# A change to a kernel

A Trainium2 kernel in raw Bass. Each change is traced through the code before it is run; then its result is given, and at the end why.

## The inputs

From the reference program:

~~~python
D_MODEL = 2048
BATCH = 1
SEQ = 256
DEPTH = 2
N_EVEN = (DEPTH + 1) // 2
N_ODD = DEPTH // 2
GLA_HEADS = 4
GLA_DK = 128
GLA_DV = 256
GLA_GATE_RANK = 16
GLA_TAU = 16.0
GLA_CHUNK = 64
DIL_PAIRS = ((128, 1), (512, 4), (2048, 16))
DIL_GROUPS = len(DIL_PAIRS)
DIL_HEADS = 4
DIL_HEAD_DIM = 128
DIL_BLOCK = 128
MLSTM_HEADS = 4
MLSTM_DQK = 128
MLSTM_DV = 256
MLSTM_CONV = 4
MLSTM_CHUNK = 64
MLA_HEADS = 8
MLA_Q_RANK = 512
MLA_KV_RANK = 512
MLA_NOPE = 128
MLA_ROPE = 64
MLA_DV = 128
ROPE_THETA = 10000.0
ATTN_BLOCK = 128
FFN_HIDDEN = -((-8 * D_MODEL) // (3 * 256)) * 256
DEEPNORM_ALPHA = (2.0 * DEPTH) ** 0.25
DEEPNORM_BETA = (8.0 * DEPTH) ** -0.25
GLA_QK_W = GLA_HEADS * GLA_DK
GLA_V_W = GLA_HEADS * GLA_DV
DIL_W = DIL_GROUPS * DIL_HEADS * DIL_HEAD_DIM
EVEN_SPLITS = (GLA_QK_W, GLA_QK_W, GLA_V_W, GLA_GATE_RANK, GLA_V_W, DIL_W, DIL_W, DIL_W)
EVEN_IN = sum(EVEN_SPLITS)
EVEN_OUT = GLA_V_W + DIL_HEADS * DIL_HEAD_DIM
MQK_W = MLSTM_HEADS * MLSTM_DQK
def setup_inputs(seed=0):
    out = dict(first_inputs(seed))
    for name, value in second_inputs(seed + 1).items():
        if name != "x":
            out[name + "_2"] = value
    return out
def setup_inputs(seed=0):
    import zlib
    import numpy as np
    out = dict(_drawn_inputs(seed))
    spreads = {}
    factors = {'even_gla_bg': 6.011,
     'even_gla_norm_g': 8.0,
     'odd_conv_b': 8.0,
     'odd_mlstm_bi': 64.0,
     'odd_mlstm_norm_g': 111.268,
     'odd_mla_qnorm_g': 8.0,
     'odd_mla_kvnorm_g': 8.0,
     'ssm_lam_re_2': 200.0,
     'ssm_lam_im_2': 36.944,
     'ssm_log_dt_2': 42.504,
     'ssm_b_re_2': 51.008,
     'ssm_b_im_2': 51.752,
     'ssm_c_re_2': 50.016,
     'ssm_c_im_2': 51.064,
     'b_glu_2': 2.671,
     'na_rpb_2': 2.883}
    for name, (base, spread) in spreads.items():
        noise = np.random.default_rng([zlib.crc32(name.encode()), seed]).standard_normal(out[name].shape)
        drawn = base * np.exp(spread * noise) if base else spread * noise
        out[name] = __import__('jax').numpy.asarray(drawn.astype(out[name].dtype))
    for name, factor in factors.items():
        out[name] = (out[name] * factor).astype(out[name].dtype)
    return out
~~~

## The kernel

This version passes the check below. Parts that the changes do not touch are left out, as marked.

~~~python
from collections import Counter
from contextlib import ExitStack, contextmanager
import math
import numpy as np
import concourse.bass as bass
from concourse import mybir
F32 = mybir.dt.float32
F32R = mybir.dt.float32r
I32 = mybir.dt.int32
ACT = mybir.ActivationFunctionType
ALU = mybir.AluOpType
AX_X = mybir.AxisListType.X
P = 128
TOK = 256
TT = TOK // P
D = 2048
KT_D = D // P
BLK = 512
# ... lines 19 to 21 left out
CHUNK = 64
# ... lines 23 to 36 left out
class Count:
# ... lines 38 to 40 left out
        self.per = {}
        self.end = 0
        self.base = 0
        self.side = None
# ... lines 45 to 47 left out
    def stage(self, side):
        self.base, self.side = self.n["unit"], side
        self.base_block = self.n["block"] + 4
    def beside(self):
        if self.side is not None:
            self.side(self.n["unit"] - self.base - 1)
    def until(self, unit):
        return self.now("unit", unit - self.n["unit"])
    def freed(self, block):
        v = block // 2 + 1
        return v if self.i is None else v + self.i * (self.per["block"] // 2)
# ... lines 59 to 75 left out
def units_of(kts, cols):
    most = max(1, UNIT // cols)
    n = -(-kts // most)
    size = -(-kts // n)
    return [(k, min(size, kts - k)) for k in range(0, kts, size)]
def build(nc, A, out, upto=99):
    ctx = ExitStack()
    base = -(-nc.sbuf_base // 64) * 64
# ... lines 84 to 93 left out
    SCR = 20480
    aT_hi = at("act_hi", SCR, [P, KT_D, TOK], F32R)
    aT_lo = at("act_lo", SCR + 4096, [P, KT_D, TOK], F32R)
    hT_hi = at("hid_hi", SCR + 8192, [P, 8, TOK], F32R)
    hT_lo = at("hid_lo", SCR + 10240, [P, 8, TOK], F32R)
# ... lines 99 to 104 left out
    def scr(off, shape, dt=F32):
        n_view[0] += 1
        assert off + int(np.prod(shape[1:])) <= 12288
        return at(f"scratch_{n_view[0]}", SCR + off, shape, dt)
# ... lines 109 to 117 left out
    lo_ready = sem("lo_ready")
    w_used = sem("w_used")
    acc_free = [sem("acc_free0"), sem("acc_free1")]
    turned = sem("turned")
# ... lines 122 to 136 left out
    def unit_load(sp, c, src, cols):
# ... lines 138 to 140 left out
        if u >= RAW_SLOTS:
            sp.wait_ge(lo_ready, c.now("unit", 1 - RAW_SLOTS))
# ... lines 143 to 149 left out
    def unit_hi(act, c, size):
        u = c.n["unit"]
        act.wait_ge(landed[u % RAW_SLOTS], c.now("unit", RAW_SLOTS, RAW_SLOTS, 16))
        if u >= SPLIT_SLOTS:
            act.wait_ge(w_used, c.now("unit", 1 - SPLIT_SLOTS))
        nc.scalar.copy(w_hi[:, u % SPLIT_SLOTS, :size], raw[:, u % RAW_SLOTS, :size]).then_inc(hi_ready, 1)
        c.n["unit"] += 1
    def unit_lo(dve, c, size):
        u = c.n["unit"]
        dve.wait_ge(hi_ready, c.now("unit", 1))
# ... lines 160 to 162 left out
    def block_split(one, eng, c, kts, cols, between=None):
        us = units_of(kts, cols)
        for j, (_, nk) in enumerate(us):
            if between is not None and j == (len(us) + 1) // 2:
                between()
                between = None
            one(eng, c, nk * cols)
            c.beside()
        c.end = c.n["unit"]
        c.n["block"] += 1
        if between is not None:
            between()
    def block_mm(pe, c, kts, cols, hi, lo, k0=0, stands=None):
        b = c.n["block"]
        pair = b % 2
        if b >= 2:
            pe.wait_ge(acc_free[pair], c.freed(b - 2))
        for k, nk in units_of(kts, cols):
            s = c.n["unit"] % SPLIT_SLOTS
            if stands is not None:
                stands(k // 2)
            pe.wait_ge(lo_ready, c.now("unit", 1))
            for j in range(nk):
                wh = w_hi[:, s, j * cols:(j + 1) * cols]
                wl = w_lo[:, s, j * cols:(j + 1) * cols]
                for m in range(TT):
                    ah = hi[:, k0 + k + j, m * P:(m + 1) * P]
                    al = lo[:, k0 + k + j, m * P:(m + 1) * P]
                    o = psum[:, 2 * pair + m, :cols]
                    nc.tensor.matmul(o, ah, wh, start=(k + j == 0), stop=False)
                    nc.tensor.matmul(o, ah, wl, start=False, stop=False)
                    last = nc.tensor.matmul(o, al, wh, start=False, stop=(k + j == kts - 1))
            last.then_inc(w_used, 1)
            c.n["unit"] += 1
            c.beside()
        c.n["block"] += 1
    def evac_at(eng, c, e, block, do):
        eng.wait_ge(w_used, c.base + e + 1)
# ... lines 201 to 203 left out
        last.then_inc(acc_free[pair], 1)
    def narrow_mm(pe, c, cols):
        pair = c.n["block"] % 2
        pe.wait_ge(acc_free[pair], c.freed(c.n["block"] - 2))
        o = psum[:cols, 2 * pair, :TOK]
        for k, nk in units_of(KT_D, cols):
            s = c.n["unit"] % SPLIT_SLOTS
            pe.wait_ge(lo_ready, c.now("unit", 1))
# ... lines 212 to 221 left out
    def evac(eng, c, end, block, dst, do):
        eng.wait_ge(w_used, c.until(end))
# ... lines 224 to 226 left out
        last.then_inc(acc_free[pair], 1)
# ... lines 228 to 238 left out
    def turn_take_hi(act, c, dst):
        act.wait_ge(turned, c.now("turn", 1))
        t = c.n["turn"]
        nc.scalar.copy(dst, psum[:, 4 + t % 2, :]).then_inc(turn_hi, 1)
        c.n["turn"] += 1
        c.n["split_turn"] += 1
    def turn_take_lo(dve, c, dst, hi):
        dve.wait_ge(turn_hi, c.now("split_turn", 1))
        t = c.n["turn"]
        nc.vector.tensor_tensor(dst, psum[:, 4 + t % 2, :], hi.bitcast(F32), ALU.subtract).then_inc(turn_free[t % 2], 1)
        c.n["turn"] += 1
        c.n["split_turn"] += 1
    def gained_hi(act, c, k, gain, hi=aT_hi):
        act.wait_ge(turned, c.now("turn", 1))
        t = c.n["turn"]
        for j in range(2):
            last = nc.scalar.activation(hi[:, k + j, :], psum[:, 4 + t % 2, j * TOK:(j + 1) * TOK], ACT.Copy,
                                        scale=gain[:, j:j + 1])
# ... lines 257 to 259 left out
    def gained_lo(dve, c, k, gain, hi=aT_hi, lo=aT_lo):
# ... lines 261 to 281 left out
    def take_act_hi(act, c, hi, kts, k0=0):
        for k in range(0, kts, 2):
            turn_take_hi(act, c, hi[:, k0 + k:k0 + k + 2, :].rearrange("p k t -> p (k t)"))
    def take_act_lo(dve, c, hi, lo, kts, k0=0):
        for k in range(0, kts, 2):
            turn_take_lo(dve, c, lo[:, k0 + k:k0 + k + 2, :].rearrange("p k t -> p (k t)"),
                         hi[:, k0 + k:k0 + k + 2, :].rearrange("p k t -> p (k t)"))
    LEAD = KT_D // 2
    LEAD_EARLY = 2
    def lead_early(one, eng, c):
        for _ in range(LEAD_EARLY):
            one(eng, c, UNIT)
    def lead_split(one, eng, c, take, prepare=None):
        if prepare is not None:
            prepare(0)
            prepare(1)
        for u in range(LEAD):
            if prepare is not None and u in (2, 4):
# ... lines 300 to 304 left out
        c.end = c.n["unit"]
        c.n["block"] += 1
    def lead_hi(act, c, gain=None, also=None):
        def take(k):
            if gain is None:
                turn_take_hi(act, c, aT_hi[:, k, :].rearrange("p k t -> p (k t)"))
            else:
                gained_hi(act, c, k.start, gain[:, k])
            if also is not None:
                also(k.start // 2)
        lead_split(unit_hi, act, c, take)
    def lead_lo(dve, c, prepare, gain=None):
        def take(k):
            if gain is None:
                turn_take_lo(dve, c, aT_lo[:, k, :].rearrange("p k t -> p (k t)"), aT_hi[:, k, :].rearrange("p k t -> p (k t)"))
            else:
                gained_lo(dve, c, k.start, gain[:, k])
        lead_split(unit_lo, dve, c, take, prepare)
    def second_block(c, e):
        first = c.base_block
        if e < 72 - 8:
            return first + (e + 16) // 8
        return first + 10 + (e - 64) // 2
    def second_stage(eng, c, one):
        block_split(one, eng, c, KT_D, BLK)
        block_split(one, eng, c, KT_D, BLK)
        for _ in range(8):
            block_split(one, eng, c, KT_D, BLK)
        for _ in range(17):
            block_split(one, eng, c, 4, BLK)
        c.side = None
    def lead_mm(pe, c, src, stands):
# ... lines 337 to 344 left out
        if b >= 2:
            pe.wait_ge(acc_free[pair], c.freed(b - 2))
        for u in range(LEAD):
# ... lines 348 to 350 left out
            pe.wait_ge(lo_ready, c.now("unit", 1))
            s = c.n["unit"] % SPLIT_SLOTS
            for j in range(2):
                wh, wl = (w[:, s, j * BLK:(j + 1) * BLK] for w in (w_hi, w_lo))
                for m in range(TT):
                    ah, al = (a[:, 2 * u + j, m * P:(m + 1) * P] for a in (aT_hi, aT_lo))
# ... lines 357 to 361 left out
            c.n["unit"] += 1
# ... lines 363 to 385 left out
    ln_vec = [[big(o, [P, D]), big(o + D, [P, D])] for o in (12544, 10784, 10912, 10240)]
# ... lines 387 to 417 left out
    def block_at(c, e):
        return c.base_block + sum(e >= end for end in c.ends)
    def mixer_stage(c, side, ends):
        c.stage(side)
        c.base -= LEAD
        c.base_block = c.n["block"] - 1
        c.ends = ends
    def taken(eng, c, e):
        b = block_at(c, e)
        eng.wait_ge(acc_free[b % 2], c.freed(b))
    def mixer_splits(one, eng, c, blocks):
        for kts, cols in blocks:
            block_split(one, eng, c, kts, cols)
# ... lines 431 to 497 left out
    def latent_item(i):
        h, m = i // 2, i % 2
        q, nk, r = slice(m * P, (m + 1) * P), P * (m + 1), slice(64 * (h % 2), 64 * (h % 2) + 64)
        return {"i": i, "n": 8 + i, "sc": l_sc, "pt": l_pt, "stat": l_stat, "cols": nk,
                "pairs": [(lqT[:, h, q], lkT[:, h, :nk]), (lqrT[r, h // 2, q], lkrT[r, :nk])],
                "add": mla_mask[:, 128:256] if m == 0 else mla_mask[:, :], "scale": 192 ** -0.5,
# ... lines 504 to 515 left out
    vs = [big(13312, [P, TT, BLK]), big(6144, [P, TT, BLK]), mv]
    acc = [big(o, [P, TT, BLK]) for o in (11264, 12288, 13312, 5120)]
    acc_last = big(4096, [P, TT, BLK])
    zeros = big(6144, [P, 256])
    y_ssm = big(14336, [P, TT, BLK])
    t_glu = big(15360, [P, TT, BLK])
    mix_post = big(16384, [P, D])
    b_glu = big(18432, [P, 512])
    mlp_post = big(2048, [P, D])
    dump = scr(0, [P, TT, D])
    GJ = 32
    T4 = 4
    NCH = TOK // T4
    par = big(19456, [P, 22, GJ])
    bst = big(2048, [P, 2, 6144])[:, :, 0:2048].rearrange("p r (n s e) -> p r n s e", s=T4, e=16)
    braw = big(4096, [P, 2, GJ, 16])
    bbar = big(5120, [P, 2, GJ, 16])
    coef = [big(o, [P, 2, GJ, 16]) for o in (4096, 10240)]
    part_a = big(6144, [P, 2, GJ, 16])
# ... lines 535 to 542 left out
    ux = scr(8192, [NCH, GJ, T4, 16])
    hs = scr(8192, [P, NCH, 2, GJ])
# ... lines 545 to 562 left out
    acc_y = big(4096, [P, TT, D])
    SEC_COLS = [3072, 0, 1024, 2048, 512, 1536, 2560, 3584]
    def sec_item(i):
        g, h, m = i // 8, i % 8 // 2, i % 2
        q = slice(m * P, (m + 1) * P)
        return {"i": i, "n": 24 + i, "sc": n_sc, "pt": n_pt, "stat": n_stat, "cols": TOK,
                "pairs": [(qT[g][:, h, q], kT[g][:, h, :])], "add": bias[:, i % 4, :] if g < 2 else zeros[:], "scale": 1.0,
# ... lines 570 to 594 left out
    def item_act(act, c, it):
        i, n, cols = it["i"], it["n"], it["cols"]
        least, total, _ = item_stat(it)
        def exp():
            act.wait_ge(att_scaled, n + 1)
            of = it["sc"][:, i % 2, :cols]
            nc.scalar.activation(of, of, ACT.Exp, bias=least, scale=-1.0, accum_out=total).then_inc(att_exped, 1)
# ... lines 602 to 606 left out
    def item_dve(dve, c, it):
        i, n, cols = it["i"], it["n"], it["cols"]
        least, total, inv = item_stat(it)
        def scale():
# ... lines 611 to 613 left out
            nc.vector.tensor_tensor_reduce(it["sc"][:, i % 2, :cols], psum[:, 6, 0:cols], it["add"], -it["scale"], 3e38,
# ... lines 615 to 618 left out
            nc.vector.tensor_scalar(it["out"], psum[:, 7, 0:P], inv, None, ALU.mult).then_inc(att_done, 1)
        return scale, finish
    def sec_starts(v):
        return {**{31 + i: i for i in range(8)}, **{54 + i: 8 + i for i in range(8)}, **{68 + i: 16 + i for i in range(8)}}.get(v)
    def ffn(which):
        if which < 2:
# ... lines 625 to 631 stand in the diff
    def fused(E, link, out, in0, scalar, in1, op0, op1, tmp):
        if tmp is None:
            return E.scalar_tensor_tensor(out=out, in0=in0, scalar=scalar, in1=in1, op0=op0, op1=op1)
        link(E.tensor_scalar(tmp, in0, scalar, None, op0))
        return E.tensor_tensor(out, tmp, in1, op1)
    def turns_of(E, link, ang_, whole, turn_, tmp=None):
# ... lines 638 to 648 left out
    def ssm_tables(pool, pc):
# ... lines 650 to 680 left out
        first, second = slice(0, 64), slice(64, 128)
        pool.wait_ge(ready("ssm_b"), 16 * 8)
        src = braw
        for k in range(T4):
            dst = coef[k % 2] if k else bbar
            times(dst, src, 0 if k else 2, 1 if k else 4, (ALU.subtract, ALU.add))
            for ri in range(2):
                G.tensor_copy(bst[first, ri, :, T4 - 1 - k, :], dst[first, ri, :, :])
# ... lines 689 to 694 left out
        for k in range(T4):
            dst = coef[k % 2]
            times(dst, src, 0, 1, (ALU.add, ALU.subtract))
            for ri in range(2):
                G.tensor_copy(cout[first, ri, :, k, :], dst[first, ri, :, :])
# ... lines 700 to 703 left out
    block = ctx.enter_context(nc.Block())
    @block.sync
    def _(sp):
        c = Count()
        def hidden(which):
            w1, w2, n, cols, kts = ffn(which)
            def step(ch, first=False):
                for col in cols(ch):
                    block_load(sp, c, w1, 0, KT_D, col, BLK)
                if not first:
                    for j in range(4):
                        block_load(sp, c, w2, (ch - 1) * kts * P, kts, j * BLK, BLK)
            step(0, True)
            step(1)
            at_ch = 2
            for trips in loops_of(which, n):
                if at_ch > 2:
                    step(at_ch)
                    at_ch += 1
# ... lines 723 to 728 stand in the diff
        for k, nk in units_of(KT_D, BLK):
            if k % 4 == 0:
                for m in range(TT):
                    col = slice(k * P, (k + 4) * P)
                    sp.dma_start(x[:, m, col], A["x"][0, m * P:(m + 1) * P, col]).then_inc(ready(f"x_in{k // 4}"), 16)
# ... lines 734 to 738 left out
        for row, kts in ((0, 8), (1024, 4)):
# ... lines 740 to 758 left out
        if upto >= 5:
            block_load(sp, c, A["w_mem_kv_2"][0], 0, KT_D, 0, BLK)
            block_load(sp, c, A["w_mem_kv_2"][0], 0, KT_D, BLK, BLK)
            def beside_loads(u):
# ... lines 763 to 769 left out
                if i is not None:
# ... lines 771 to 773 left out
            c.stage(beside_loads)
# ... lines 775 to 784 left out
            c.stage(None)
# ... lines 786 to 794 left out
    def _(pool):
# ... lines 796 to 802 left out
        for dst, src in ((wg2[:], A["even_gla_wg2"][0]), (gla_bg[:], A["l_gla_bg"]), (restart[:], A["c_restart"]),
                         (chunk_pred[:], A["c_chunk_pred"]), (dil_mask[:], A["c_dil_mask"])):
# ... lines 805 to 807 left out
        def vectors(n, which, layer):
            name = f"vec{n}"
            spread(ln_vec[n][0][:], A[f"{which}_g"][layer:layer + 1, :]).then_inc(ready(name), 16)
            spread(ln_vec[n][1][:], A[f"{which}_b"][layer:layer + 1, :]).then_inc(ready(name), 16)
# ... lines 812 to 890 left out
    def _(act):
# ... lines 892 to 894 left out
        def blocks_only(n, kts):
            for _ in range(n):
                block_split(unit_hi, act, c, kts, BLK)
        def layer_norm(n):
            if upto > n:
                lead_early(unit_hi, act, c)
# ... lines 901 to 904 left out
        def square_quarter(src, q, away=dump):
            for m in range(TT):
                col = slice(q * BLK, (q + 1) * BLK)
                last = A_(away[:, m, col], src[:, m, col], ACT.Square, accum_out=sumsq[:, 4 * m + q:4 * m + q + 1])
            last.then_inc(ready("squared"), 1)
        def row_rms(k):
            act.wait_ge(ready("square_sum"), k)
            root(rms[:, 0:2], rms[:, 2:4], eps6, 1 / D).then_inc(ready("row_rms"), 1)
# ... lines 913 to 940 left out
        def root(dst, src, eps_, scale=1.0):
            return A_(dst, src, ACT.Sqrt, bias=eps_, scale=scale)
        def squares(src, dst, away=None):
# ... lines 944 to 946 left out
            away = psum[:, 6 + k % 2, :] if away is None else away[:, k % 2, :]
# ... lines 948 to 954 left out
        def odd_act(u):
# ... lines 956 to 972 left out
            if e == 17:
                act.wait_ge(w_used, c.base + 18)
                nc.scalar.copy(tail_T[:], psum[:72, 2 * (b % 2), :TOK]).then_inc(acc_free[b % 2], 1)
# ... lines 976 to 1046 left out
            if e == 64:
                act.wait_ge(ready("ml_rows"), 1)
                for n in range(4):
                    ch = slice(n * CHUNK, (n + 1) * CHUNK)
# ... lines 1051 to 1086 left out
        def even_act(u):
# ... lines 1088 to 1095 left out
            if e == 16:
                act.wait_ge(w_used, c.base + 17)
                nc.scalar.copy(g1T[:], psum[:16, 2 * (b % 2), :TOK]).then_inc(acc_free[b % 2], 1)
# ... lines 1099 to 1110 left out
            if e == 25:
                act.wait_ge(ready("gla_b"), 1)
                A_(ge[:], gb[:], ACT.Exp, scale=1 / 16).then_inc(ready("gla_e"), 1)
            if e == 26:
                A_(gla_a[:], gb[:], ACT.Exp, scale=-1 / 16).then_inc(ready("gla_e"), 1)
                A_(gdec[:], gb[:].rearrange("p (n l) -> p n l", l=CHUNK)[:, :, CHUNK - 1], ACT.Exp, scale=1 / 16).then_inc(ready("gla_e"), 1)
            if e == 27:
                act.wait_ge(ready("gla_end"), 1)
                A_(gke[:], gke[:], ACT.Exp, scale=1 / 16).then_inc(ready("gla_e"), 1)
# ... lines 1120 to 1136 left out
            if 62 <= e < 66:
                if e == 62:
                    act.wait_ge(ready("even_small"), 16 * 6)
                gained_hi(act, c, 2 * (e - 62), gla_g, hT_hi)
# ... lines 1141 to 1149 left out
            if 0 <= i < 8 and e % 2 == 0:
                least, total, _ = (d_stat[:, k, i:i + 1] for k in range(3))
                act.wait_ge(att_scaled, i + 1)
                of = d_sc[:, i % 2, 0:384 * (i % 2 + 1)]
                A_(of, of, ACT.Exp, bias=least, scale=-1.0, accum_out=total).then_inc(att_exped, 1)
            if wide_turn(e) is not None:
                i, (t0, _) = wide_turn(e)
                act_turn(act, c, wide_pt(i, t0, 3))
            if e in (128, 133):
                k = 2 * (128, 133).index(e)
                turn_take_hi(act, c, aT_hi[:, k:k + 2, :].rearrange("p k t -> p (k t)"))
        def second_act(u):
            e = u - 4
            t = c.n["turn"]
            b0 = 0 if e < -16 else second_block(c, e)
# ... lines 1165 to 1177 left out
            if e == -16:
# ... lines 1179 to 1181 left out
                root(mem_rs, mem_rs, eps6, 1 / D).then_inc(ready("mem_root"), 1)
# ... lines 1183 to 1189 left out
            if e == -9:
                act.wait_ge(ready("mem_scale"), 1)
                evac_at(act, c, e, b0, lambda m, o: A_(tok_rows[:, m, :], o, ACT.Copy, scale=mem_rs[:, m:m + 1]))
# ... lines 1193 to 1196 left out
            if e == -1:
                evac_at(act, c, e, b0, lambda m, o: A_(mv[:, m, :], o, ACT.Copy, scale=mem_rs[:, m:m + 1]))
            if e == -3:
                act.wait_ge(ready("x_sum"), 1)
                root(x_rs, x_rs, eps6, 1 / D).then_inc(ready("x_root"), 1)
            if e == 7:
                act.wait_ge(ready("x_scale"), 1)
                evac_at(act, c, e, b0, lambda m, o: A_(tok_rows[:, m, :], o, ACT.Copy, scale=x_rs[:, m:m + 1]))
# ... lines 1205 to 1213 left out
            if e in (15, 23, 39, 47, 63):
                scale = x_rs if e in (23, 47) else x_rsq
                if e == 15:
                    act.wait_ge(ready("ssm_ux"), 16 * TT * T4)
                evac_at(act, c, e, b0, lambda m, o: A_(tok_rows[:, m, :], o, ACT.Copy, scale=scale[:, m:m + 1]))
            if e in (31, 55):
                evac_at(act, c, e, b0, lambda m, o: A_(vs[e // 55][:, m, :], o, ACT.Copy, scale=x_rs[:, m:m + 1]))
# ... lines 1221 to 1233 left out
            if i is not None:
                item_act(act, c, sec_item(i))[0]()
            i = sec_starts(e - 2)
            if i is not None:
# ... lines 1238 to 1269 left out
            if e in (65, 67, 69, 71):
                evac_at(act, c, e, b0, lambda m, o: nc.scalar.copy(acc[(e - 65) // 2][:, m, :], o))
# ... lines 1272 to 1274 left out
            if e in (75, 76):
                k = 12 + 2 * (e - 75)
                turn_take_hi(act, c, aT_hi[:, k:k + 2, :].rearrange("p k t -> p (k t)"))
# ... lines 1278 to 1290 left out
            if e in (92, 94, 96, 98):
# ... lines 1292 to 1296 left out
                if q == 3:
                    act.wait_ge(ready("post_sum"), 1)
                    root(post_sum, post_sum, eps6, 1 / D).then_inc(ready("post_root"), 1)
# ... lines 1300 to 1306 left out
        def hidden(which):
            w1, w2, n, cols, kts = ffn(which)
            r, h = ft_r[which // 2], ft_h[which // 2]
            def take_block(end, b, col, before):
                if which < 2:
                    if before is not None:
                        act.wait_ge(acc_free[before % 2], c.freed(before))
                    evac(act, c, end, b, lambda m: r[:, m, :], lambda m, o, s: A_(o, s, ACT.Silu))
                else:
                    if c.n["hidden_h"]:
                        act.wait_ge(ready("hidden_h"), c.now("hidden_h"))
                    evac(act, c, end, b, lambda m: r[:, m, :], lambda m, o, s: A_(o, s, ACT.Relu, scale=mlp_rs[:, m:m + 1]))
                    act.wait_ge(acc_free[b % 2], c.freed(b))
# ... lines 1320 to 1323 left out
            def step(ch, last_second=None, also=None):
                def beside(u):
                    if also is not None:
                        also(u)
                    if 6 <= u < 6 + kts // 2:
                        k = 2 * (u - 6)
                        turn_take_hi(act, c, hT_hi[:, k:k + 2, :].rearrange("p k t -> p (k t)"))
                start = c.n["block"]
                if last_second is None:
                    start -= 1
                else:
                    c.stage(beside)
                    block_split(unit_hi, act, c, KT_D, BLK)
                end0 = c.end
                def mid():
                    take_block(end0, start, 0, last_second)
                block_split(unit_hi, act, c, KT_D, BLK, mid)
                end1 = c.end
                second = (lambda: take_block(end1, start + 1, BLK, None)) if which == 2 else None
                if last_second is None:
                    if second:
                        second()
                else:
                    for j in range(4):
                        block_split(unit_hi, act, c, kts, BLK, second if j == 0 else None)
                    c.stage(None)
            step(0)
            step(1, c.n["block"] - 1, ssm_first if which == 1 else None)
            for n_loop, trips in enumerate(loops_of(which, n)):
                if n_loop:
# ... lines 1354 to 1360 stand in the diff
                    c.base += 24
                blocks_only(4, kts)
                return
            between = None
            for j in range(4):
                block_split(unit_hi, act, c, kts, BLK, between)
                between = squares_of_out(c.n["block"] - 1, j)
            between()
        def squares_of_out(b, j):
            def go():
                act.wait_ge(acc_free[b % 2], c.freed(b))
                square_quarter(acc_y, j)
            return go
        lead_early(unit_hi, act, c)
        lead_hi(act, c)
        mixer_stage(c, even_act, EVEN_ENDS)
        mixer_splits(unit_hi, act, c, EVEN_BLOCKS)
        blocks_only(4, 4)
        c.stage(None)
        layer_norm(1)
        if upto >= 2:
            hidden(0)
            layer_norm(2)
        if upto >= 3:
            mixer_stage(c, odd_act, ODD_ENDS)
            mixer_splits(unit_hi, act, c, ODD_BLOCKS)
            blocks_only(4, 8)
            c.stage(None)
# ... lines 1389 to 1391 left out
        if upto >= 5:
            second_stage(act, c, unit_hi)
        if upto >= 6:
            for u in (98, 99):
                unit_hi(act, c, UNIT)
# ... lines 1397 to 1401 left out
            root(mlp_rs, mlp_rs, eps6, 1 / D).then_inc(ready("mlp_root"), 1)
# ... lines 1403 to 1406 left out
    def _(dve):
# ... lines 1408 to 1412 left out
        def add_out(end, b, dst, j, scale=None):
            def do(m, o, s):
                if scale is None:
                    return TENS(o, o, s, ALU.add)
                return STT(out=o, in0=o, scalar=scale, in1=s, op0=ALU.mult, op1=ALU.add)
            return lambda: evac(dve, c, end, b, lambda m: dst[:, m, j * BLK:(j + 1) * BLK], do)
        def with_stats(add, b, j):
            def go():
                add()
                dve.wait_ge(acc_free[b % 2], c.freed(b))
                for m in range(TT):
                    last = V.bn_stats(stats[:, m, :, :].rearrange("p c s -> p (c s)")[:, 6 * j:6 * j + 6],
# ... lines 1425 to 1439 stand in the diff
                last = V.bn_aggr(mean_var[:, m, :], stats[:, m, :, :].rearrange("p c s -> p (c s)"))
            last.then_inc(ready("ln_stats"), 1)
            dve.wait_ge(ready("ln_stats"), n)
        def ln_quarter(n, q):
            g, b = ln_vec[n - 1]
            if q == 0:
# ... lines 1446 to 1472 left out
        def add_normed(k, g, g_ready):
            row_rms(k)
            dve.wait_ge(ready(g_ready), 16)
            for q in range(4):
                col = slice(q * BLK, (q + 1) * BLK)
                for m in range(TT):
                    last = STT(out=acc_y[:, m, col], in0=acc_y[:, m, col], scalar=rms[:, m:m + 1], in1=g[:, col],
                               op0=ALU.mult, op1=ALU.mult)
# ... lines 1481 to 1487 stand in the diff
            c.n["done"] += 1
        def even_dve(u):
            e = u - 4
            b = block_at(c, e)
            if e in (9, 10, 17, 18, 31, 32, 58, 59, 66, 67, 74, 75, 82, 83, 90, 91, 98, 99):
                c.n["turn"] += 1
# ... lines 1494 to 1546 left out
            if 62 <= e < 66:
                gained_lo(dve, c, 2 * (e - 62), gla_g, hT_hi, hT_lo)
            if wide_turn(e) is not None:
# ... lines 1550 to 1566 left out
            if e in (128, 133):
                k = 2 * (128, 133).index(e)
                turn_take_lo(dve, c, aT_lo[:, k:k + 2, :].rearrange("p k t -> p (k t)"),
                             aT_hi[:, k:k + 2, :].rearrange("p k t -> p (k t)"))
# ... lines 1571 to 1593 left out
        def odd_dve(u):
# ... lines 1595 to 1610 left out
            if e in (18, 20, 22, 23):
                k = {18: 0, 20: 2, 22: 4, 23: 6}[e]
                gained_lo(dve, c, k, (qn_g if k < 4 else kvn_g)[:, k % 4:k % 4 + 2], hT_hi, hT_lo)
# ... lines 1614 to 1662 left out
            if e in (58, 61, 65, 70):
                k = 2 * (58, 61, 65, 70).index(e)
                turn_take_lo(dve, c, hT_lo[:, k:k + 2, :].rearrange("p k t -> p (k t)"),
                             hT_hi[:, k:k + 2, :].rearrange("p k t -> p (k t)"))
# ... lines 1667 to 1702 left out
            if e in (60, 61):
                for n in (2 * e - 120, 2 * e - 119):
                    ch = slice(n * CHUNK, (n + 1) * CHUNK)
                    last = (n + 1) * CHUNK - 1
                    link(V.tensor_tensor_scan(rows[:, R_M, ch], zrow[:], rows[:, R_A, ch], m_prev[:, n:n + 1], ALU.add, ALU.max))
# ... lines 1708 to 1778 left out
        def second_dve(u):
            e = u - 4
            b0 = 0 if e < -16 else second_block(c, e)
            if -20 <= e < -12:
                gained_lo(dve, c, 2 * (e + 20), g_mem[:, 2 * (e + 20):2 * (e + 20) + 2])
# ... lines 1784 to 1790 stand in the diff
            if e in (-15, -13, -11, -9):
                ln_quarter(4, (e + 15) // 2)
            if e == -14:
                dve.wait_ge(ready("mem_root"), 1)
                V.reciprocal(mem_rs, mem_rs).then_inc(ready("mem_scale"), 1)
# ... lines 1796 to 1829 left out
            if i is not None:
# ... lines 1831 to 1833 left out
            if i is not None:
# ... lines 1835 to 1838 left out
            if i is not None:
# ... lines 1840 to 1853 left out
            if e in (73, 75, 77, 79):
                to = acc[(e - 73) // 2]
                evac_at(dve, c, e, b0, lambda m, o: TENS(to[:, m, :], to[:, m, :], o, ALU.add))
            if e in (75, 76):
                k = 12 + 2 * (e - 75)
                turn_take_lo(dve, c, aT_lo[:, k:k + 2, :].rearrange("p k t -> p (k t)"),
                             aT_hi[:, k:k + 2, :].rearrange("p k t -> p (k t)"))
            if e == 81:
                dve.wait_ge(ready("b_glu_in"), 16)
                evac_at(dve, c, e, b0, lambda m, o: TENS(t_glu[:, m, :], o, b_glu[:], ALU.add))
# ... lines 1864 to 1874 left out
            if e in (83, 85, 87, 89, 91, 93, 95, 97):
                q = (e - 83) // 2 % 4
                to, ratio = acc[q], (mq_ratio if e < 91 else ys_ratio)
                evac_at(dve, c, e, b0, lambda m, o: STT(out=to[:, m, :], in0=o, scalar=ratio[:, m:m + 1], in1=to[:, m, :],
# ... lines 1879 to 1923 left out
        def hidden(which):
            w1, w2, n, cols, kts = ffn(which)
            r, h = ft_r[which // 2], ft_h[which // 2]
            dst = x if which < 2 else acc_y
            tail = slice(3 * BLK, 4 * BLK)
            if which < 2:
# ... lines 1930 to 1932 left out
            else:
                last = V.memset(acc_y[:, :, tail], 0.0)
            link(last)
            def take_second(end, b):
                dve.wait_ge(acc_free[(b - 1) % 2], c.freed(b - 1))
                evac(dve, c, end, b, lambda m: h[:, m, :], lambda m, o, s: TENS(o, r[:, m, :], s, ALU.mult))
            def first_out(end, b, j):
                if which < 2:
# ... lines 1941 to 1948 stand in the diff
                        k = 2 * (u - 6)
                        turn_take_lo(dve, c, hT_lo[:, k:k + 2, :].rearrange("p k t -> p (k t)"),
                                     hT_hi[:, k:k + 2, :].rearrange("p k t -> p (k t)"))
                start = c.n["block"]
                if ch is None:
                    start -= 1
                else:
                    c.stage(beside)
                    block_split(unit_lo, dve, c, KT_D, BLK, before)
                block_split(unit_lo, dve, c, KT_D, BLK)
                end1 = c.end
                if ch is None:
                    return lambda: take_second(end1, start + 1)
                out_ = (lambda: take_second(end1, start + 1)) if which < 2 else None
                for j in range(4):
                    block_split(unit_lo, dve, c, kts, BLK, out_)
                    e, b = c.end, c.n["block"] - 1
                    out_ = first_out(e, b, j) if first_outs and j < 3 else add_out(e, b, dst, j)
                c.stage(None)
                return out_
            after = step(None, None, False)
            after = step(1, after if which < 2 else None, True)
            if which == 1:
                ssm_ratio()
            for n_loop, trips in enumerate(loops_of(which, n)):
                if n_loop:
                    step(2, add_out(c.end, c.n["block"] - 1, dst, 3), False, True)
# ... lines 1976 to 2000 stand in the diff
        mixer_splits(unit_lo, dve, c, EVEN_BLOCKS)
        residual(4, 1, None)
        c.stage(None)
        layer_norm(1)
        if upto >= 2:
            hidden(0)
            layer_norm(2)
        if upto >= 3:
            mixer_stage(c, odd_dve, ODD_ENDS)
            mixer_splits(unit_lo, dve, c, ODD_BLOCKS)
            residual(8, 3, None)
            c.stage(None)
# ... lines 2013 to 2015 left out
        if upto >= 5:
            second_stage(dve, c, unit_lo)
        if upto >= 6:
            for u in (98, 99):
                unit_lo(dve, c, UNIT)
# ... lines 2021 to 2031 left out
    def _(pe):
# ... lines 2033 to 2043 left out
        def block_taken(e):
            b = second_block(c, e)
            pe.wait_ge(acc_free[b % 2], c.freed(b))
        def tiles(src, k):
            turn(pe, c, [src[:, m, (k + j) * P:(k + j + 1) * P] for j in range(2) for m in range(TT)])
        def even_pe(v):
# ... lines 2050 to 2100 left out
            if 62 <= v < 66:
                h = v - 62
                pe.wait_ge(ready("gla_done"), h + 1)
                latent_turns.append(c.n["turn"])
                tiles(g_o, 2 * h)
            if wide_turn(v) is not None:
# ... lines 2107 to 2142 left out
        def odd_pe(v):
# ... lines 2144 to 2170 left out
            if v in (58, 61, 65, 70):
                h = 2 * (58, 61, 65, 70).index(v)
                pe.wait_ge(att_done, 8 + 2 * h + 4)
                latent_turns.append(c.n["turn"])
# ... lines 2175 to 2247 left out
        def second_pe(v):
            if -20 <= v < -12:
# ... lines 2250 to 2252 left out
                lead_turns.append(c.n["turn"])
# ... lines 2254 to 2259 left out
            if -8 <= v < 0:
                k = 2 * (v + 8)
                pe.wait_ge(ready("x_quarter"), 12 + k // 4 + 1)
                lead_turns.append(c.n["turn"])
# ... lines 2264 to 2288 left out
            if i is not None:
# ... lines 2290 to 2293 left out
            if i is not None:
                item_pe(pe, c, sec_item(i))[1]()
            i = sec_starts(v - 3)
            if i is not None:
# ... lines 2298 to 2343 left out
        def hidden(which):
            w1, w2, n, cols, kts = ffn(which)
            h = ft_h[which // 2]
            def hidden_stands(second, times):
                if which < 2:
                    pe.wait_ge(acc_free[second % 2], c.freed(second))
                else:
                    pe.wait_ge(ready("hidden_h"), times)
            def turn_hidden(k):
                turn(pe, c, [h[:, m, (k + j) * P:(k + j + 1) * P] for j in range(2) for m in range(TT)])
            def step(second, times, also=None):
                def beside(u):
                    if also is not None:
                        also(u)
                    if 2 <= u < 2 + kts // 2:
                        if u == 2:
                            hidden_stands(second, times)
                        turn_hidden(2 * (u - 2))
                if second is not None:
                    c.stage(beside)
                    block_mm(pe, c, KT_D, BLK, aT_hi, aT_lo)
                block_mm(pe, c, KT_D, BLK, aT_hi, aT_lo)
                if second is not None:
                    pe.wait_ge(turn_free[0], c.now("turn", 1, 2))
                    pe.wait_ge(turn_free[1], c.now("turn", 0, 2))
                    for _ in range(4):
                        block_mm(pe, c, kts, BLK, hT_hi, hT_lo)
                    c.stage(None)
            step(None, 0)
            step(c.n["block"] - 1, 2)
            for n_loop, trips in enumerate(loops_of(which, n)):
                if n_loop:
# ... lines 2376 to 2390 stand in the diff
        lead_mm(pe, c, of_x, lambda q: pe.wait_ge(ready(f"x_in{q}"), 16 * TT))
        mixer_stage(c, even_pe, EVEN_ENDS)
        block_mm(pe, c, KT_D, BLK, aT_hi, aT_lo)
        narrow_mm(pe, c, 16)
        for _ in range(13):
            block_mm(pe, c, KT_D, BLK, aT_hi, aT_lo)
# ... lines 2397 to 2399 left out
        for _ in range(4):
            block_mm(pe, c, 8, BLK, hT_hi, hT_lo)
        all_turned()
        c.stage(None)
        for _ in range(4):
            block_mm(pe, c, 4, BLK, aT_hi, aT_lo)
# ... lines 2406 to 2408 left out
        if upto >= 3:
            lead_mm(pe, c, of_x, lambda q: pe.wait_ge(ready("x_quarter"), 4 + q + 1))
            mixer_stage(c, odd_pe, ODD_ENDS)
            block_mm(pe, c, KT_D, BLK, aT_hi, aT_lo)
            narrow_mm(pe, c, 72)
            block_mm(pe, c, KT_D, BLK, aT_hi, aT_lo)
            all_turned()
            for k0, n in ((0, 3), (4, 4)):
                for _ in range(n):
                    block_mm(pe, c, 4, BLK, hT_hi, hT_lo, k0)
            for _ in range(5):
                block_mm(pe, c, KT_D, BLK, aT_hi, aT_lo)
            for t in latent_turns:
                turn_stands(pe, t)
            for _ in range(4):
                block_mm(pe, c, 8, BLK, hT_hi, hT_lo)
            all_turned()
            c.stage(None)
            for _ in range(4):
                block_mm(pe, c, 8, BLK, aT_hi, aT_lo)
# ... lines 2429 to 2431 left out
        if upto >= 5:
            block_mm(pe, c, KT_D, BLK, aT_hi, aT_lo, 0, batch_stands)
            block_mm(pe, c, KT_D, BLK, aT_hi, aT_lo)
            block_mm(pe, c, KT_D, BLK, aT_hi, aT_lo, 0, lambda u: batch_stands(8 + u))
            for _ in range(7):
                block_mm(pe, c, KT_D, BLK, aT_hi, aT_lo)
            for k0, n in ((0, 4), (4, 4), (12, 1), (8, 4), (0, 4)):
                all_turned()
                for _ in range(n):
                    block_mm(pe, c, 4, BLK, aT_hi, aT_lo, k0)
            c.stage(None)
# ... lines 2443 to 2446 left out
def program(nc, shapes, dtypes, upto=99):
    aps = {n[3:]: nc.dram_tensor(n, shapes[n], dtypes[n], kind="ExternalInput").ap() for n in shapes}
    out = nc.dram_tensor("out_x", (1, TOK, D), F32, kind="ExternalOutput").ap()
    build(nc, aps, out, upto)
def tables():
# ... lines 2452 to 2458 left out
    for m in range(TT):
        q = np.arange(P)[:, None] + m * P
        k = np.arange(P * (m + 1))[None, :]
        for window, dilation in ((128, 1), (512, 4), (2048, 16)):
            ok = (k <= q) & ((q - k) % dilation == 0) & (q - k <= window)
            parts.append(np.where(ok, 0.0, NEG).astype(f))
# ... lines 2465 to 2521 left out
~~~

## The check

Each version is built for the chip and then run in the instruction-level simulator with its race detector on. The run must end, and the outputs must be finite and agree with the reference within bounds. A version can fail by a data race, a semaphore race, a deadlock, NaN or inf, wrong values, a read of memory that it has not written, or a refusal by the build. The simulator fills memory that was never written with NaN and refuses most reads of bytes that still belong to an earlier tile.

## Change 1, to the kernel above

~~~diff
--- before.py
+++ after.py
@@ -625,7 +625,10 @@
             return A["ffn_wgu"][which], A["ffn_wd"][which], HID // 512, lambda ch: (ch * 512, ch * 512 + HID), 4
         return A["w_ff1_2"][0], A["w_ff2_2"][0], FF // 1024, lambda ch: (ch * 1024, ch * 1024 + 512), 8
     def loops_of(which, n):
-        return (5, n - 8) if which == 1 else (n - 2,)
+        return (5, n - 9) if which == 1 else (n - 3,)
+    def last_turn(u, kts, first):
+        k = 2 * (u - first)
+        return k if 0 <= k < kts else None
     def ffn_body(kts):
         n = 16 + 4 * len(units_of(kts, 512))
         return {"unit": n, "block": 6, "turn": kts // 2, "split_turn": kts // 2, "hidden_h": 2 if kts == 8 else 0}
@@ -723,6 +726,7 @@
                 with c.loop(sp, trips, {"unit": ffn_body(kts)["unit"]}) as i:
                     step(i + at_ch)
                 at_ch += trips
+            step(n - 1)
             for j in range(4):
                 block_load(sp, c, w2, (n - 1) * kts * P, kts, j * BLK, BLK)
         w = A["even_w_in"][0]
@@ -1354,7 +1358,11 @@
                     step(7, c.n["block"] - 5, ssm_turns)
                 with c.loop(act, trips, ffn_body(kts)) as i:
                     step(i, c.n["block"] - 5)
-            take_act_hi(act, c, hT_hi, kts)
+            def last_turns(u):
+                k = last_turn(u, kts, 20 + kts // 2)
+                if k is not None:
+                    turn_take_hi(act, c, aT_hi[:, k:k + 2, :].rearrange("p k t -> p (k t)"))
+            step(n - 1, c.n["block"] - 5, last_turns)
             if which < 2:
                 if which == 1:
                     c.stage(second_act)
@@ -1425,15 +1433,27 @@
                                       x[:, m, j * BLK:(j + 1) * BLK])
                 last.then_inc(ready("ln_cols"), 1)
             return go
+        def outs_beside(kts, out_of, before=None):
+            side, u0, b0 = c.side, c.n["unit"], c.n["block"]
+            per = len(units_of(kts, BLK))
+            outs = [(-1, before)] if before is not None else []
+            outs += [(per * (j + 1) - 1, out_of(u0 + per * (j + 1), b0 + j, j)) for j in range(4)]
+            def also(u):
+                e = u + c.base - u0 - 4
+                while outs and outs[0][0] <= e:
+                    outs.pop(0)[1]()
+                if side is not None:
+                    side(u)
+            c.side = also
+            return outs
         def residual(kts, n, scale=ALPHA):
-            out_ = None
+            outs = outs_beside(kts, lambda end, b, j: with_stats(add_out(end, b, x, j, scale), b, j))
             for j in range(4):
-                block_split(unit_lo, dve, c, kts, BLK, out_)
-                b = c.n["block"] - 1
-                out_ = with_stats(add_out(c.end, b, x, j, scale), b, j)
+                block_split(unit_lo, dve, c, kts, BLK)
             if upto > n:
                 lead_early(unit_lo, dve, c)
-            out_()
+            for _, out_ in outs:
+                out_()
         def ln_aggregate(n):
             dve.wait_ge(ready("ln_cols"), 4 * n)
             for m in range(TT):
@@ -1481,7 +1501,6 @@
                 link(last)
                 TENS(x[:, :, col], x[:, :, col], acc_y[:, :, col], ALU.add).then_inc(ready("x_quarter"), 1)
         pr = lambda k: par[:, k, :]
-        held = []
         def done(name):
             k = 88 + c.n["done"] % 8
             V.tensor_copy(smalls[:, k:k + 1], ident[:, 0:1]).then_inc(ready(name), 1)
@@ -1784,7 +1803,6 @@
                 if e == -13:
                     done("mem_turned")
             if e == -17:
-                held[0]()
                 ln_aggregate(4)
                 dve.wait_ge(ready("mem_squared"), 1)
                 V.reduce_sum(mem_rs, mem_sq.rearrange("p (m q) -> p m q", q=4), AX_X).then_inc(ready("mem_sum"), 1)
@@ -1941,8 +1959,10 @@
                     return add_out(end, b, x, j, ALPHA)
                 return lambda: evac(dve, c, end, b, lambda m: dst[:, m, j * BLK:(j + 1) * BLK],
                                     lambda m, o, s: V.tensor_copy(o, s))
-            def step(ch, before, first_outs, passed=False):
+            def step(ch, before, first_outs, passed=False, also=None):
                 def beside(u):
+                    if also is not None:
+                        also(u)
                     if passed and 4 <= u < 20:
                         c.n["turn"] += 1
                     if 6 <= u < 6 + kts // 2:
@@ -1976,25 +1996,28 @@
                 end, b = c.end, c.n["block"] - 1
                 with c.loop(dve, trips, ffn_body(kts) | {"dve_step": 0}):
                     step(2, add_out(end, b, dst, 3), False)
-            end, b = c.end, c.n["block"] - 1
-            add_out(end, b, dst, 3)()
-            take_act_lo(dve, c, hT_hi, hT_lo, kts)
-            out_ = None
+            def last_turns(u):
+                k = last_turn(u, kts, 20 + kts // 2)
+                if k is not None:
+                    turn_take_lo(dve, c, aT_lo[:, k:k + 2, :].rearrange("p k t -> p (k t)"),
+                                 aT_hi[:, k:k + 2, :].rearrange("p k t -> p (k t)"))
+            before = step(2, add_out(c.end, c.n["block"] - 1, dst, 3), False, False, last_turns)
             if which == 1:
                 c.stage(second_dve)
                 c.base += 24
+            def out_of(end, b, j):
+                out_ = add_out(end, b, dst, j)
+                return with_stats(out_, b, j) if which < 2 else out_
+            outs = outs_beside(kts, out_of, before)
             for j in range(4):
-                block_split(unit_lo, dve, c, kts, BLK, out_)
-                b = c.n["block"] - 1
-                out_ = add_out(c.end, b, dst, j)
-                if which < 2:
-                    out_ = with_stats(out_, b, j)
+                block_split(unit_lo, dve, c, kts, BLK)
             if which == 1:
-                held.append(out_)
                 return
+            c.side = None
             if which < 2 and upto > 2 * which + 2:
                 lead_early(unit_lo, dve, c)
-            out_()
+            for _, out_ in outs:
+                out_()
         lead_early(unit_lo, dve, c)
         lead_lo(dve, c, None)
         mixer_stage(c, even_dve, EVEN_ENDS)
@@ -2376,15 +2399,20 @@
                     step(c.n["block"] - 5, 0, ssm_turns)
                 with c.loop(pe, trips, ffn_body(kts)) as i:
                     step(c.n["block"] - 5, 4 + 2 * i)
-            hidden_stands(c.n["block"] - 5, 2 * n)
-            for k in range(0, kts, 2):
-                turn_hidden(k)
+            up = c.n["block"] + 1
+            def last_turns(u):
+                k = last_turn(u, kts, 16 + kts // 2)
+                if k is not None:
+                    if k == 0:
+                        hidden_stands(up, 2 * n)
+                    turn_hidden(k)
+            step(c.n["block"] - 5, 2 * n - 2, last_turns)
             wait_turns(pe, c)
             if which == 1:
                 c.stage(second_pe)
                 c.base += 24
             for _ in range(4):
-                block_mm(pe, c, kts, BLK, hT_hi, hT_lo)
+                block_mm(pe, c, kts, BLK, aT_hi, aT_lo)
         def of_x(m, k):
             return x[:, m, k * P:(k + 1) * P]
         pe.wait_ge(ready("ident"), 16)
~~~

### Trace

1. The diff, hunk by hunk.
- `loops_of`: one trip fewer, (5, n-9) or (n-3). New `last_turn(u, kts, first)`.
- sync: an extra `step(n - 1)` before the last w2 loads.
- act: the last `take_act_hi` into hT becomes a full `step(n - 1, ...)` whose side takes turns into aT_hi.
- dve: new `outs_beside`. It replaces the `between` slots in `residual` and in the last down blocks of `hidden`. It touches acc_free, PSUM banks 0..3 and x or acc_y.
- dve: `held` and `held[0]()` go.
- dve: `step` gains `also`; the last turns go to aT_lo.
- pe: the last turns move to units 16+kts//2 and onward; the last four down blocks read aT instead of hT.

2. Chunk counts. HID = 5632, so n = 11 for which < 2. For which 1: step 0, step 1, five trips 2..6, step 7, n-9 = 2 trips 8..9, then step 10. For which 0: 8 trips 2..9, then 10. On sync `step(ch)` loads w2 of ch-1, so `step(10)` loads chunk 9 and the tail loads chunk 10. Sync, act, dve and pe each add the same 16 + 4·units units, and act, dve and pe 6 blocks. This closes.

3. Unit sizes. `ffn_body` has `16 + 4 * len(units_of(kts, 512))`, so 16 k-tiles make 8 units, 2 k-tiles each. kts = 4 gives 2 units per down block, kts = 8 gives 4. A step has 24 or 32 units. PE's last turns are at u = 18, 19 (kts 4) or 20..23 (kts 8). Act and dve take them at 22, 23 or 24..27, all inside the step.

4. Does overwriting aT in the last step hit the up-projection? PE reads aT at units 0..15 and issues the turns after unit 18 or 20. The Trainium skill's TensorE page says matmuls start and complete in program order, and act waits on `turned`, so those reads are finished. hT is left alone for d0..d3, which read the previous chunk. This closes.

5. Are the hidden waits right? `up = c.n["block"] + 1` is the second up block of this step. `hidden_stands(up, 2 * n)` waits for its acc_free or for hidden_h = 2n. The step itself uses 2n-2, chunk n-2. In the loop 4+2i at i = 0 (chunk 2) fits the same series. For kts 4, dve's `take_second` runs after its unit 16 and needs PE unit 15 and act's evacuation of the first up block, which act issues before its split 16, so PE's wait at u = 18 is met. This closes.

6. The last down blocks of which 1 read aT, k = 0..3, at relative units 0..7. `c.stage(second_pe)` with `c.base += 24` makes these v = -24..-17. `if -20 <= v < -12:` turns the memory from v = -20, relative unit 4. Act and dve take it at e = -20, their relative unit 8, and dve's `gained_lo(dve, c, 2 * (e + 20), ...)` writes aT_lo k = 0, 1 by default. PE still reads k = 0, 1 at relative unit 6 and k = 2, 3 at unit 7, both after the turns that act waits for.

7. Is anything else ordering that? Act's split of unit 8 waits for `c.now("unit", 1 - SPLIT_SLOTS)`, so unit 6 is finished only if SPLIT_SLOTS <= 2. Dve's `out 1` at relative unit 7 covers only units 0..3. SPLIT_SLOTS and the act lines around e = -20 are left out. A race on aT is therefore possible here but not proven. The old code read hT in this place.

8. `outs_beside` in numbers. `e = u + c.base - u0 - 4`, and `u + c.base` is the unit just split, so e is the relative unit minus 4. Out j becomes due at e >= per*(j+1)-1: relative units 5, 7 (kts 4), then 9, 11; or 7, 11, 15 (kts 8). `before` is due at relative unit 3.

9. Against PE with kts 4: block 1 starts at unit 2 and needs `before`, run by dve after unit_lo(3). That needs act's split 3, which needs PE unit 3-SPLIT_SLOTS. With two slots or more that is unit 1 or earlier, already computable. Block 2 starts at unit 4 and needs out 0 at dve unit 5: the same distance. For `residual`, `lead_early` calls no `beside`, and the remaining outs run after it; splits 8 and 9 need nothing from outs 2 and 3 while the slots last. For which 1, out 3 comes at relative unit 11, e = -17, and `also` pops it ahead of `side`, so it precedes `ln_aggregate(4)`. The removal of `held` closes.

10. Who else waits for these outs? For which 2, act does not use `blocks_only`. It runs `block_split(unit_hi, act, c, kts, BLK, between)` with `between = squares_of_out(c.n["block"] - 1, j)`, whose first line is `act.wait_ge(acc_free[b % 2], c.freed(b))`. These lines are unchanged.

11. Run by hand, kts = 8, relative units, blocks B0..B3. Act splits 0..3 (B0, between None). In B1 `len(us)` = 4, so `between` fires at j == 2, after splits 4 and 5. Act then waits until B0 is freed. The counter of that pair reaches `freed(B0)` only with B0's own evacuation; earlier blocks of the pair count lower.

12. Dve side. After the step, `c.stage(None)` sets base to the current unit, and u0 is the same value. `before` runs after unit_lo(3) and frees the previous d3, the other pair. Out 0, which frees B0, is due at e >= 3, after unit_lo(7). Units 4 and 5 are split. unit_lo(6) does `dve.wait_ge(hi_ready, c.now("unit", 1))`, which needs act's split 6.

13. Is there another path to that increment? Act issues split 6 only behind its acc_free wait, and its queue does not pass a wait. Dve reaches out 0 only behind unit_lo(6) and unit_lo(7). PE increments neither hi_ready nor acc_free. So act waits for dve's out 0, and dve waits for act's split 6: a closed cycle, whatever SPLIT_SLOTS is. In the old code out 0 was itself the `between` of B1, after dve unit 5, which met act's wait.

14. For which 0 and 1 act returns after `blocks_only(4, kts)` without this wait, so the cycle is only in the final MLP.

15. Weighing. The act/dve cycle in the last four down blocks of `hidden(2)` occurs on every schedule and rests on printed lines. The aT overlap after `hidden(1)` comes earlier in the run but depends on a slot count and act lines that are left out. The forecast is a hang, with the data race as the alternative.

Verdict before the run: it deadlocks (chance of passing: 4 in 100).

### Result

The version failed with a data race.

~~~text
RaceCondition: Single-core race (core 0)
READ(act_hi_53) without proper synchronization with prior op WRITE(act_hi_53) which is Activation instruction #1198, but this READ is only synchronized with Activation instructions through #1196.
Prior Instruction I-5501 : ACT Activation wait:S[turned]>=194 out=[dt.float32r@act_hi_53_set:[[4096, 128], [1, 256]]] in=[dt.float32@psum_set+2560:[[4096, 128], [1, 256]], 0, dt.float32@big_115_173_set+272:[[704, 128], [1, 1]], 0] func=ActivationFunctionType.Copy 
Current Instruction I-18358 :  PE Matmult wait:S[lo_ready]>=784 out=[dt.float32@psum_set+1024:[[4096, 128], [1, 512]]] in=[dt.float32r@weights_hi_50_set+3072:[[4096, 128], [1, 512]], dt.float32r@act_hi_53_set:[[4096, 128], [1, 128]]] start_tensor_calc=True stop_tensor_calc=False tile_size=(128, 128) tile_position=(0, 0) 
~~~

## Trying a fix

Step 7 found it: `lo_ready` >= 784 is PE's relative unit 6, rereading k = 0 in `act_hi_53`; the unordered write is Activation #1198, behind `turned` >= 194. Clearance must come from tile placement. Step 13's cycle and `dump`, over `aT_hi` in `hidden(2)`, also need repair.

~~~diff
--- before.py
+++ after.py
@@ -524,4 +524,5 @@
     mlp_post = big(2048, [P, D])
     dump = scr(0, [P, TT, D])
+    dump_last = scr(8192, [P, TT, D])
     GJ = 32
     T4 = 4
@@ -1362,4 +1363,5 @@
                 k = last_turn(u, kts, 20 + kts // 2)
                 if k is not None:
+                    k += KT_D - kts
                     turn_take_hi(act, c, aT_hi[:, k:k + 2, :].rearrange("p k t -> p (k t)"))
             step(n - 1, c.n["block"] - 5, last_turns)
@@ -1372,5 +1374,7 @@
             between = None
             for j in range(4):
-                block_split(unit_hi, act, c, kts, BLK, between)
+                block_split(unit_hi, act, c, kts, BLK)
+                if between is not None:
+                    between()
                 between = squares_of_out(c.n["block"] - 1, j)
             between()
@@ -1378,5 +1382,5 @@
             def go():
                 act.wait_ge(acc_free[b % 2], c.freed(b))
-                square_quarter(acc_y, j)
+                square_quarter(acc_y, j, dump_last)
             return go
         lead_early(unit_hi, act, c)
@@ -2000,4 +2004,5 @@
                 k = last_turn(u, kts, 20 + kts // 2)
                 if k is not None:
+                    k += KT_D - kts
                     turn_take_lo(dve, c, aT_lo[:, k:k + 2, :].rearrange("p k t -> p (k t)"),
                                  aT_hi[:, k:k + 2, :].rearrange("p k t -> p (k t)"))
@@ -2413,5 +2418,5 @@
                 c.base += 24
             for _ in range(4):
-                block_mm(pe, c, kts, BLK, aT_hi, aT_lo)
+                block_mm(pe, c, kts, BLK, aT_hi, aT_lo, KT_D - kts)
         def of_x(m, k):
             return x[:, m, k * P:(k + 1) * P]
~~~

With kts = 4 the last hidden tiles sit at k = 12..15. Memory reaches them through turns that PE issues from relative unit 10, after its last read at 7. Each square now waits after splits 7, 11 and 15, which dve's outs need. `dump_last` covers hT, whose reads end before B0, and fits 8192 + 4096 = 12288 exactly. Left-out memory code that writes scratch is the main remaining risk; passing is likelier than not. Chance of passing: 77 in 100.

The patched version passed the check.

The run confirms that the patched version passes (it was not run on a chip). The patch cures the race: the tiles at k = 12..15 are read before memory turns reach them. "Clearance must come from tile placement" is false: a wait of ACT on `w_used` for the last read would also order the write. The cycle and `dump` hunks were not run alone, so neither is proven.

## Why change 1 failed

The rule, from the message and the code, is that every overwrite by another engine must be ordered after the last read, by a wait on the reader or by a chain of waits and queue order, and a `turned` count covers only matmuls that PE issued before that turn. Before the change `hT` protected these reads, because the memory stage writes `aT`. A chip is open to the same race: the engines synchronise only through semaphores, so the block may multiply memory activations (not run).

The trace in hindsight. Steps 6 and 7 found the pair, but step 7 left it "possible", and step 15 ranked a later cycle above it. Safety needed `SPLIT_SLOTS` <= 2, whereas the printed stages work at a lag of four (`e = u - 4`, PE turns at 2, ACT takes at 6), and `hidden(1)` runs before `hidden(2)`. The message settles the count: the matmul reads `weights_hi` at offset 3072 for the first k-tile of a unit, and a unit is 1024 words, so it is slot 3 and there are at least four slots.

The cycle of steps 10 to 13 survives a recount. It is a second fault that the failing run did not reach. The rule it breaks is that a wait may not stand ahead of work that its own release needs. The patched version lacks it, because each square now follows the whole next block, or the last split.

No step visited `dump = scr(0, [P, TT, D])`. Its 4096 words are exactly `aT_hi`, which the final down blocks now read, while `square_quarter` writes there. That third fault (not run) is removed by `scr(8192, ...)`, over `hT`.

To carry over. When a block's operand moves to another buffer, find the next stage's first write to that buffer and the wait or chain of waits that orders it after the block's last read. Check scratch views at the same offset too.
